# Transformer block with attention, bidirectional state-space mixing and gated feed-forward layer

A Trainium2 kernel in Tile, and a series of changes to it. Each change is traced through the code, then its result is given.

The kernel processes 512 tokens of width 1024 and keeps near-fp32 precision by splitting the operands of its projections into a high and a low `F32R` part, of whose four products `mm3()` sums three. `weights()` lists the weight blocks from `w_kv` to `w_o` in the order of use; `wload()` loads a block into a `raw` tile, `presplit()` turns it into a `whi` and a `wlo` tile of four buffers each, and `wnext()` hands out a pair while splitting ahead. `xbc()` runs under `manual_schedule`, which keeps the code's order on PE, Activation, DVE and Pool. Among its twelve projections it steps the generators `krope()` and `qrope()`, after them `zproj()`, and at both places it issues transposes from the `inner` table. Data dependencies between engines and DMAs become semaphores, and each tag's slots are reused once the last access to the earlier tile is done.

## The inputs

The reference program's inputs, by name, type and shape:

~~~text
x: float32 [1, 512, 1024]
w_in: float32 [1, 1024, 5408]
q_norm: float32 [1, 64]
k_norm: float32 [1, 64]
conv_w: float32 [1, 5, 1536]
conv_b: float32 [1, 1536]
dt_bias_f: float32 [1, 16]
dt_bias_b: float32 [1, 16]
a_log_f: float32 [1, 16]
a_log_b: float32 [1, 16]
d_skip: float32 [1, 16]
ssd_norm: float32 [1, 1024]
w_attn_proj: float32 [1, 512, 1024]
w_ssd_proj: float32 [1, 1024, 1024]
w_out: float32 [1, 1024, 1024]
norm1_pre: float32 [1, 1024]
norm1_post: float32 [1, 1024]
norm2_pre: float32 [1, 1024]
norm2_post: float32 [1, 1024]
w_gate_up: float32 [1, 1024, 5632]
w_down: float32 [1, 2816, 1024]
~~~

## The kernel

This version passes the check below. Parts that the changes do not touch are left out, as marked.

~~~python
import numpy as np
from contextlib import ExitStack
from itertools import chain
import concourse.bass as bass
import concourse.tile as tile
from concourse import mybir
F32 = mybir.dt.float32
F32R = mybir.dt.float32r
BF16 = mybir.dt.bfloat16
I32 = mybir.dt.int32
U32 = mybir.dt.uint32
AF = mybir.ActivationFunctionType
ALU = mybir.AluOpType
AX = mybir.AxisListType
PSUM = bass.MemoryType.PSUM
DRAM = bass.MemoryType.DRAM
P = 128
D = 1024
S = 512
NT = S // P
KD = D // P
HD = 64
NQ = 8
NKV = 2
DFF = 2816
NF = DFF // P
EPS = 1e-6
NG = 2
XBH = 4
KVH = (0, 1, 3)
RBK = (5, 2)
RK = 5
XAT = (0, 0, 2, 4, 6, 8, 8, 8, 8)
WARM = 9
AHEAD = 2
C_TRIF, C_TRIB, C_ID, C_DEL, C_END = 0, 128, 256, 384, 392
R_DTB, R_AL, R_D, R_QK, R_END = 0, 32, 64, 80, 336
NPLAIN = 3
class Halves:
    def __init__(self, tiles):
        self.tiles = tiles
    def __getitem__(self, at):
        p, c = at
        i = c.start // 512
        return self.tiles[i][p, c.start - 512 * i : c.stop - 512 * i]
class Block:
    def __init__(self, ctx, tc, a, out):
        self.tc, self.nc, self.a, self.out = tc, tc.nc, a, out
        self.V, self.A, self.G, self.T = tc.nc.vector, tc.nc.scalar, tc.nc.gpsimd, tc.nc.tensor
        pool = lambda name, bufs, **kw: ctx.enter_context(tc.tile_pool(name=name, bufs=bufs, **kw))
# ... lines 51 to 55 left out
        self.bp = self.early.enter_context(tc.tile_pool(name="bp", bufs=4))
        self.sp = self.early.enter_context(tc.tile_pool(name="sp", bufs=1))
        self.pp = pool("pp", 2, space=PSUM)
        self.dp = pool("dp", 1, space=DRAM)
        self.n = 0
        self.wseq, self.wraw, self.wready = self.weights(), [], []
    def nm(self, s):
        self.n += 1
        return f"{s}_{self.n}"
    SLOTS = {"x": 14, "z": 8, "q": 15, "t": 17, "e": 21}
    def slot(self, tag, shape, dt=F32, name="s"):
        pool = self.mp if tag == "t" else self.sp
        return pool.tile([P] + list(shape), dt, tag=tag, name=self.nm(name), bufs=self.SLOTS[tag])
    def const(self, shape, dt=F32, name="c"):
        n = self.nm(name)
        return self.cp.tile(list(shape), dt, tag=n, name=n)
    def tiny(self, n, name="t", dt=F32):
        return self.tp.tile([P, 16], dt, tag=name, name=self.nm(name))[:, :n]
    def ps(self, tag):
        return self.pp.tile([P, 512], F32, tag=tag, name=self.nm(tag))
    def load(self, dst, src):
        self.nc.sync.dma_start(dst, src)
    def weights(self):
        a = self.a
        for k0, kn in ((0, 3), (3, 3), (6, 2)):
            yield a["w_kv"][:, k0 : k0 + kn, :], kn * 288, "v" if k0 == 0 else "g"
        for j in range(12):
            yield a["w_xbc"][j], 1024, "g"
        for n in range(2):
            for i in range(4):
                yield a["w_z"][n, i], 1024, "g"
        for j in range(2 * KD):
            yield a["w_g"][j], 1024, "g"
        for j in range(KD):
            yield a["w_ap"][j], 512, "g"
        for j in range(KD):
            yield a["w_sp"][j], 1024, "g"
        for j in range(KD):
            yield a["w_o"][j], 1024, "gggggvvv"[j]
    def wload(self):
        c = next(self.wseq, None)
        if c is not None:
            src, n, lo = c
            raw = self.wp.tile([P, 1024], F32, tag="raw", name=self.nm("raw"))
            self.load(raw[:, :n], src)
            self.wraw.append((raw, n, lo))
    def wnext(self, ahead=AHEAD):
        while len(self.wready) <= ahead and self.presplit():
            pass
        return self.wready.pop(0)
    def presplit(self):
        if not self.wraw:
            self.wload()
        if not self.wraw:
            return False
        raw, n, lo = self.wraw.pop(0)
        e = self.V if lo == "v" else self.G
        h, l = (self.wp.tile([P, 1024], F32R, tag=s, name=self.nm(s), bufs=4) for s in ("whi", "wlo"))
        self.A.copy(h[:, :n], raw[:, :n])
        e.tensor_tensor(l[:, :n], raw[:, :n], h[:, :n].bitcast(F32), ALU.subtract)
        self.wready.append((h, l))
        return True
    def square_sum(self, dst, src, scale=1.0):
        j = self.tp.tile([P, 512], BF16, tag="junk", name=self.nm("junk"), bufs=1)
        self.A.activation(j, src, AF.Square, scale=scale, accum_out=dst)
    def row_rstd(self, ss, dst, sqrt=False):
        V = self.V
        s2 = ss.rearrange("p (t i) -> p t i", i=2)
        v = self.tiny(NT, "rv")
        V.tensor_tensor(v, s2[:, :, 0], s2[:, :, 1], ALU.add)
        V.tensor_scalar(v, v, 1.0 / D, EPS, ALU.mult, ALU.add)
        V.tensor_copy(dst, self.rsqrt(v, NT, sqrt))
        diag = self.slot("t", [NT, P], name="diag")
        for t in range(NT):
            V.tensor_scalar(diag[:, t], self.ident, dst[:, t : t + 1], None, ALU.mult)
        return diag.rearrange("p t s -> p (t s)")
    def spread(self, diag, bank, tag):
        p = self.ps(bank)
        self.T.matmul(p, self.ones, diag, start=True, stop=True)
        row = self.slot(tag, [S], name="row")
        self.A.copy(row, p)
        return row
    def mm3(self, o, lh, ll, rh, rl, first, last):
        self.T.matmul(o, ll, rh, start=first, stop=False)
        self.T.matmul(o, lh, rl, start=False, stop=False)
        self.last_mm = self.T.matmul(o, lh, rh, start=False, stop=last)
    def hilo(self, hi, lo, src):
        self.last_hi = self.A.copy(hi, src)
        self.V.tensor_tensor(lo, src, hi.bitcast(F32), ALU.subtract)
    def rsqrt(self, v, n, sqrt=False):
        V = self.V
        nv, y, t = (self.tiny(n, s) for s in ("rn", "ry", "rt"))
        V.tensor_scalar(nv, v, -0.5, None, ALU.mult)
        if sqrt:
            self.last_sqrt = self.A.activation(t, v, AF.Sqrt)
            V.reciprocal(y, t)
        return self.newton(v, nv, y, t, 1 if sqrt else 3)
    def newton(self, v, nv, y, t, steps):
        V = self.V
        if steps > 1:
            yi = y.bitcast(I32)
            V.tensor_scalar(yi, v.bitcast(I32), 1, None, ALU.arith_shift_right)
            V.tensor_scalar(yi, yi, -1, 0x5F3759DF, ALU.mult, ALU.add)
        for _ in range(steps):
            if v.shape[-1] == 1:
                V.tensor_scalar(t, y, y, nv, ALU.mult, ALU.mult)
            else:
                V.tensor_tensor(t, y, y, ALU.mult)
                V.tensor_tensor(t, t, nv, ALU.mult)
            V.scalar_tensor_tensor(y, t, 1.5, y, ALU.add, ALU.mult)
        return y
    def rms_cols(self, halves, sqrt=False, scale=1.0):
        V, A = self.V, self.A
        ss = self.tiny(2, "ss")
        for i, h in enumerate(halves):
            self.square_sum(ss[:, i : i + 1], h, scale)
            if i == 0:
                V.tensor_scalar(ss[:, 0:1], ss[:, 0:1], 1.0 / D, EPS, ALU.mult, ALU.add)
        v = self.tiny(1, "rv")
        V.tensor_scalar(v, ss[:, 1:2], 1.0 / D, ss[:, 0:1], ALU.mult, ALU.add)
        return self.rsqrt(v, 1, sqrt)
    def gain(self, name, tag):
        g = []
        for i in range(2):
            t = self.slot(tag, [512], name="gn")
            self.load(t, self.a[name][i * 512 : i * 512 + 512].partition_broadcast(P))
            g.append(t)
        return g
    def setup(self):
# ... lines 185 to 188 left out
        raws = [self.wp.tile([P, 1024], F32, tag="raw", name=self.nm("raw")) for _ in range(3)]
        raws.append(Halves([self.slot("q", [512], name="raw") for _ in range(2)]))
        wh, wl = ([self.wp.tile([P, 1024], F32R, tag=n, name=self.nm(n), bufs=4) for _ in range(4)] for n in ("whi", "wlo"))
        gcol = self.const([P, KD], name="gcol")
        self.cst = cst = self.const([P, C_END], name="cst")
        self.ident = cst[:, C_ID : C_ID + P]
        half = lambda w, k: w[k // 2][:, k % 2 * 512 : k % 2 * 512 + 512]
        for k in range(KD):
            xT.append(self.slot("t", [S], name="xT"))
            self.load(xT[k], a["xT"][k * P : k * P + P])
            if k == 0:
                self.load(gcol, a["norm1_pre"])
            self.load(half(raws, k), a["w_q"][k // 2, :, k % 2 * 512 : k % 2 * 512 + 512])
            if k == 4:
                self.load(self.ident, a["cst"][:, C_ID : C_ID + P])
# ... lines 204 to 211 left out
        with self.tc.manual_schedule(engines=engines):
# ... lines 213 to 218 left out
            for k in range(KD):
                xh.append(self.slot("q", [S], F32R, "xh"))
                xl.append(self.slot("x", [S], F32R, "xl"))
                A.mul(xh[k], xT[k], gcol[:, k : k + 1])
                A.copy(half(wh, k), half(raws, k))
                V.scalar_tensor_tensor(xl[k], xT[k], gcol[:, k : k + 1], xh[k].bitcast(F32), ALU.mult, ALU.subtract)
                last = (V if k < 1 else G).tensor_tensor(half(wl, k), half(raws, k), half(wh, k).bitcast(F32), ALU.subtract)
                for t, i in xs[XAT[k] : XAT[k + 1]]:
                    self.square_sum(ss[:, 2 * t + i : 2 * t + i + 1], x[t][i])
# ... lines 228 to 230 left out
            for k in range(KD):
                for t in range(NT):
                    tok = slice(t * P, t * P + P)
                    self.mm3(pq[t], xh[k][:, tok], xl[k][:, tok], half(wh, k), half(wl, k), k == 0, k == KD - 1)
                    if (k, t) == RBK:
                        T.matmul(rb, self.ones, diag, start=True, stop=True)
        self.hT = [[self.bp.tile([P, 4, S], F32R, tag="b8", name=self.nm("hT")) for _ in range(2)] for _ in range(2)]
        q = [self.slot("t", [512], name="q") for _ in range(NT)]
        rbs = self.slot("t", [S], name="rbs")
        first = A.copy(rbs, rb)
        for k in range(KD):
            h = self.slot("t", [S], name="h")
            V.scalar_tensor_tensor(h, xT[k], gcol[:, k : k + 1], rbs, ALU.mult, ALU.mult)
            self.hilo(*self.hk(self.hT, k), h)
            with self.tc.issue_after(first.ins):
                for _ in range(KVH.count(k)):
                    self.presplit()
            if k == XBH:
                self.early_hi = self.last_hi
        with self.tc.issue_after(self.last_hi.ins):
            for t in range(NT):
                A.mul(q[t], pq[t], self.rstd[:, t : t + 1])
        self.load(cst[:, 0:C_ID], a["cst"][:, 0:C_ID])
        self.load(cst[:, C_DEL:C_END], a["cst"][:, C_DEL:C_END])
# ... lines 255 to 268 left out
    def hk(self, T2, k, sl=slice(0, S)):
        return T2[0][k // 4][:, k % 4, sl], T2[1][k // 4][:, k % 4, sl]
    def rope_tables(self):
        V = self.V
        tab = self.slot("t", [2, NT, HD], name="tab")
        self.load(tab, self.a["rope"])
        cos, sin = tab[:, 0], tab[:, 1]
        gq = self.rows[:, R_QK : R_QK + 256].rearrange("p (i d) -> p i d", i=4)
        self.rc = self.slot("t", [2, NT, HD], name="rc")
        self.rs = self.slot("t", [2, NT, HD], name="rs")
        for j, sc in ((0, HD ** -0.5), (1, 1.0)):
            for dst, tab, gi in ((self.rc, cos, 2 * j), (self.rs, sin, 2 * j + 1)):
                V.scalar_tensor_tensor(dst[:, j], tab, sc, gq[:, gi].unsqueeze(1).to_broadcast([P, NT, HD]), ALU.mult, ALU.mult)
        self.qT = []
        self.kT = [[self.slot("q", [S], F32R, "kT") for _ in range(2)] for _ in range(NKV)]
    def head_squares(self, src, i):
        sq = self.slot("t", [512], name="sq")
        self.A.activation(sq, src, AF.Square)
        self.V.tensor_reduce(self.hr[0][:, 8 * i : 8 * i + 8], self.hv(sq), AX.X, ALU.add)
    def head_rstd(self):
        ss, nv, y, t = self.hr
        self.V.tensor_scalar(ss, ss, 1.0 / HD, EPS, ALU.mult, ALU.add)
        self.V.tensor_scalar(nv, ss, -0.5, None, ALU.mult)
        self.newton(ss, nv, y, t, 3)
        self.hr = y
    def head_rope(self, src, cos, sin, nh):
        n = nh * HD
        h3 = lambda z: z.rearrange("p (h d) -> p h d", h=nh)
        v5 = lambda z: z.rearrange("p (h e b d) -> p h e b d", h=nh, e=2, b=2)
        b1, b2 = self.slot("t", [n], name="b1"), self.slot("t", [n], name="b2")
        for b in range(2):
            self.G.tensor_tensor(v5(b2)[:, :, :, b], v5(src)[:, :, :, 1 - b], sin(b), ALU.mult)
        self.V.tensor_tensor(h3(b1), h3(src), cos, ALU.mult)
        return b1, b2
    def head_norm(self, b1, b2, nh, r):
        h = b1.rearrange("p (h d) -> p h d", h=nh)
        self.V.tensor_tensor(b1, b1, b2, ALU.add)
        self.V.tensor_tensor(h, h, r.unsqueeze(2).to_broadcast([P, nh, HD]), ALU.mult)
        return h
    def trr(self, dst, src):
        self.T.transpose(dst.bitcast(F32R), src, self.identr)
    def qrope(self, q, t):
        tab = self.rs[:, 0, t].rearrange("p (e b d) -> p e b d", e=2, b=2)
        bb = self.head_rope(q, self.rc[:, 0, t].unsqueeze(1).to_broadcast([P, NQ, HD]),
                            lambda b: tab[:, :, b].unsqueeze(1).to_broadcast([P, NQ, 2, 16]), NQ)
        yield
        r = self.head_norm(*bb, NQ, self.hr[:, 8 * t : 8 * t + 8])
        yield
        for i in range(2):
            st = self.slot("t", [4, 2, HD], F32R, "stq")
            self.hilo(st[:, :, 0], st[:, :, 1], r[:, 4 * i : 4 * i + 4])
            self.stq[t].append(st)
        yield
    def q_transposed(self, h):
        p = self.ps("sb")
        for t in range(NT):
            self.trr(p[:, t * P : t * P + P], self.stq[t][h // 4][:, h % 4].rearrange("p e d -> p (e d)"))
        qT = self.slot("q", [S], F32R, "qT")
        (self.A.copy if h % 2 else self.V.tensor_copy)(qT, p)
        self.qT.append(qT)
    def kvproj(self):
        V, A, T, a = self.V, self.A, self.T, self.a
        w = []
        for k0, kn in ((0, 3), (3, 3), (6, 2)):
            with self.tc.issue_after(self.early_hi.ins):
                h, l = self.wnext()
            for k in range(kn):
                w.append((h[:, k * 288 : k * 288 + 288], l[:, k * 288 : k * 288 + 288]))
        self.vt = self.const([P, NT, NKV * HD], name="vt")
        self.dtr = self.const([P, NT, 32], name="dtr")
        kk = self.slot("t", [NT, NKV * HD], name="k")
        pks = [self.ps(tag) for tag in ("sb", "sb", "sa", "sa")]
        for k in range(KD):
            for t, pk in enumerate(pks):
                hh, hl = self.hk(self.hT, k, slice(t * P, t * P + P))
                self.mm3(pk[:, :288], hh, hl, *w[k], k == 0, k == KD - 1)
        for t, pk in enumerate(pks):
            A.copy(kk[:, t], pk[:, :128])
            A.copy(self.vt[:, t], pk[:, 128:256])
            V.tensor_tensor(self.dtr[:, t], pk[:, 256:288], self.rows[:, R_DTB : R_DTB + 32], ALU.add)
        return kk
    def krope(self, kk):
        V, A = self.V, self.A
        cos, sin = self.slot("t", [NT, NKV, HD], name="kc"), self.slot("t", [NT, NKV, HD], name="ks")
        self.G.tensor_copy(cos, self.rc[:, 1].unsqueeze(2).to_broadcast([P, NT, NKV, HD]))
        self.G.tensor_copy(sin, self.rs[:, 1].unsqueeze(2).to_broadcast([P, NT, NKV, HD]))
        s5 = sin.rearrange("p t g (e b d) -> p (t g) e b d", e=2, b=2)
        bb = self.head_rope(kk.rearrange("p t d -> p (t d)"), cos.rearrange("p t g d -> p (t g) d"),
                            lambda b: s5[:, :, :, b], NT * NKV)
        yield
        r = self.head_norm(*bb, NT * NKV, self.hr[:, 32:40])
        yield
        for half in range(2):
            st = [self.slot("t", [4, 2, HD], F32R, "stk") for _ in range(2)]
            src = r[:, 4 * half : 4 * half + 4].unsqueeze(2).to_broadcast([P, 4, 2, HD])
            A.copy(st[0], src)
            V.tensor_tensor(st[1], src, st[0].bitcast(F32), ALU.subtract)
            self.stk.append(st)
        yield
    def k_transposed(self, half):
        V, A = self.V, self.A
        for e in range(2):
            p = self.ps("sb")
            for i in range(4):
                self.trr(p[:, i * P : i * P + P], self.stk[half][e][:, i].rearrange("p e d -> p (e d)"))
            p4 = p.rearrange("p (t g s) -> p t g s", t=2, g=2)
            for g in range(NKV):
                dst = self.kT[g][e][:, half * 256 : half * 256 + 256].rearrange("p (t s) -> p t s", t=2)
                (A.copy if g else V.tensor_copy)(dst, p4[:, :, g])
    def decays(self):
        V, A, T = self.V, self.A, self.T
        new = lambda name: self.const([P, NT, 32], name=name)
        packs = []
        def tmp(name):
            i = len(packs) % 4
            if i == 0:
                packs.append(self.slot("t", [4, NT, 32], name="dk"))
            else:
                packs.append(packs[-1])
            return packs[-1][:, i]
        x = self.dtr
# ... lines 390 to 392 left out
        A.activation(u, ax, AF.Exp, scale=-1.0)
        V.tensor_single_scalar(w, u, 1.0, ALU.add)
        A.activation(ln, w, AF.Ln)
        V.tensor_single_scalar(d, w, 1.0, ALU.subtract)
        V.tensor_single_scalar(m, d, 0.0, ALU.is_equal)
        V.tensor_tensor(d, d, m, ALU.add)
        V.reciprocal(d, d)
        V.tensor_tensor(ln, ln, u, ALU.mult)
        V.tensor_tensor(ln, ln, d, ALU.mult)
        V.tensor_tensor(m, m, u, ALU.mult)
        V.tensor_tensor(ln, ln, m, ALU.add)
        self.dt = dt = new("dt")
        V.scalar_tensor_tensor(dt, x, 0.0, ln, ALU.max, ALU.add)
        ea = self.rows[:, R_AL : R_AL + 32]
        with self.tc.issue_after(self.last_silu.ins):
# ... lines 408 to 411 left out
        adt = tmp("adt")
        V.scalar_tensor_tensor(adt, dt, -1.0, ea.unsqueeze(1).to_broadcast([P, NT, 32]), ALU.mult, ALU.mult)
        af, ab = (z.rearrange("p (c h) -> p c h", c=NT) for z in (tmp("ab").rearrange("p c h -> p (c h)")[:, i : i + 64] for i in (0, 64)))
        V.tensor_copy(af, adt[:, :, 0:16])
        V.tensor_copy(ab, adt[:, :, 16:32])
        f2 = lambda z: z.rearrange("p c h -> p (c h)")
        yield
        p = self.ps("sc")
        T.matmul(p[:, 0:64], self.cst[:, C_TRIF : C_TRIF + P], f2(af), start=True, stop=True)
# ... lines 421 to 428 left out
        A.activation(self.dec, tot, AF.Exp)
        V.tensor_tensor(tot, tot, fg, ALU.subtract)
        A.activation(self.wst, tot, AF.Exp)
        V.tensor_tensor(self.wst, self.wst, dt, ALU.mult)
        V.tensor_tensor(v, v, fg, ALU.subtract)
        stl = self.slot("t", [NT, 32, 4], F32R, "stl")
        str_ = self.slot("t", [NT, 32, 4], F32R, "str")
        one = self.ones.rearrange("p (a b) -> p a b", a=NT)
        for st, src, j, o in ((stl, v, 2, 0), (str_, fg, 0, 2)):
            V.tensor_copy(st[:, :, :, j], src)
            V.tensor_tensor(st[:, :, :, j + 1], src, st[:, :, :, j].bitcast(F32), ALU.subtract)
            V.tensor_copy(st[:, :, :, o], one)
            V.tensor_copy(st[:, :, :, o + 1], one)
        self.lT = self.const([P, NT, P], F32R, "lT")
        self.rT = self.const([P, NT, P], F32R, "rT")
        yield
        for st, dst in ((stl, self.lT), (str_, self.rT)):
            p = self.ps("sc")
            for c in range(NT):
                T.transpose(p[:, c * P : c * P + P].bitcast(F32R), st[:, c].rearrange("p r j -> p (r j)"), self.identr)
            A.copy(dst, p.rearrange("p (c s) -> p c s", c=NT))
        yield
    def xbc(self, qs, kk, z):
        V, A, T, a = self.V, self.A, self.T, self.a
        self.xs = [[self.slot("x", [512], name="xs") for _ in range(2)] for _ in range(NT)]
        self.Bt, self.BT, self.CT = [], [], []
        self.stk, self.stq = [], [[] for _ in range(NT)]
        def heads():
            self.head_squares(kk.rearrange("p t d -> p (t d)"), NT)
            self.head_rstd()
        k, q = self.krope(kk), [self.qrope(qs[t], t) for t in range(NT)]
        go = lambda g: lambda: next(g)
        tasks = {0: [heads], 1: [go(k)], 2: [go(k), go(q[0])], 3: [go(k), go(q[0]), go(q[1])],
                 4: [go(q[0]), go(q[1]), go(q[2])], 5: [go(q[1]), go(q[2]), go(q[3])], 6: [go(q[2]), go(q[3])], 7: [go(q[3])]}
        xt = lambda half, c: lambda: self.x_transposed(half, u, c)
        kt = lambda half: lambda: self.k_transposed(half)
        bt = lambda g: lambda: self.b_transposed(u[8 + g])
        qt = lambda h: lambda: self.q_transposed(h)
        inner = {5: ([], [kt(0)]), 6: ([kt(1)], [xt(0, 0)]), 7: ([xt(0, 1)], [xt(0, 2)]), 8: ([xt(0, 3)], []),
                 9: ([], [qt(0)]), 10: ([xt(1, 0), qt(1)], [xt(1, 1)]), 11: ([xt(1, 2), qt(2)], [xt(1, 3), qt(3)]),
                 12: ([qt(4), bt(0)], [qt(5), qt(6)]), 13: ([bt(1), qt(7)], [])}
        u = []
        def silu():
            self.last_silu = A.activation(u[-1], u[-1], AF.Silu)
            if len(u) > 8:
                (self.BT if len(u) < 11 else self.CT).append(u[-1])
        engines = {getattr(mybir.EngineType, n) for n in ("PE", "Activation", "DVE", "Pool")}
        with self.tc.manual_schedule(engines=engines):
            for j in range(12):
                wh, wl = self.wnext(3)
                p = self.ps(("mm", "sc")[j // 2 % 2])
                first, second = inner.get(j, ([], []))
                self.chan_major(p, wh, wl, self.hT, ks=range(4), last=False)
                for f in first:
                    f()
                self.chan_major(p, wh, wl, self.hT, ks=range(4, KD), first=False)
                for f in second:
                    f()
                un = self.slot("z" if j < 8 else "x", [S], name="u")
                A.activation(un, p, AF.Identity, bias=self.cw[:, j, 5:6], scale=self.cw[:, j, 2:3])
                if u:
                    silu()
                u.append(un)
                for k, lo_o, n, lo_i in ((0, 2, S - 2, 0), (1, 1, S - 1, 0), (3, 0, S - 1, 1), (4, 0, S - 2, 2)):
                    V.scalar_tensor_tensor(un[:, lo_o : lo_o + n], p[:, lo_i : lo_i + n], self.cw[:, j, k : k + 1],
                                           un[:, lo_o : lo_o + n], ALU.mult, ALU.add)
                for f in tasks.get(j, ()):
                    f()
            for j in (12, 13):
                for half in inner[j]:
                    next(z)
                    if len(self.CT) < 2:
                        silu()
                    for f in half:
                        f()
    def x_transposed(self, half, u, c):
        p = self.ps("sa")
        for i in range(4):
            self.T.transpose(p[:, i * P : i * P + P], u[4 * half + i][:, c * P : c * P + P], self.ident)
        self.A.copy(self.xs[c][half], p)
    def b_transposed(self, u):
        p = self.ps("sa")
        for c in range(NT):
            self.T.transpose(p[:, c * P : c * P + P], u[:, c * P : c * P + P], self.ident)
        b = self.slot("x", [NT, P], name="Bt")
        self.A.copy(b, p.rearrange("p (c n) -> p c n", c=NT))
        self.Bt.append(b)
    def chan_major(self, p, wh, wl, hT, sl=slice(0, S), ks=range(KD), first=True, last=True):
        ks = list(ks)
        for k in ks:
            hh, hl = self.hk(hT, k, sl)
            c = slice(k * P, k * P + P)
            self.mm3(p[:, sl], wh[:, c], wl[:, c], hh, hl, first and k == ks[0], last and k == ks[-1])
    def zproj(self):
        self.z = [[None, None] for _ in range(NT)]
        for n in range(2):
            w = [self.wnext(3 - i) for i in range(4)]
            for t in range(NT):
                p = self.ps("mm")
                for k in range(KD):
                    hh, hl = self.hk(self.hT, k, slice(t * P, t * P + P))
                    wh, wl = w[k // 2]
                    c = slice((k % 2) * 512, (k % 2) * 512 + 512)
                    self.mm3(p, hh, hl, wh[:, c], wl[:, c], k == 0, k == KD - 1)
                    if k == 3:
                        yield 2.6
                z = self.slot("z", [512], name="z")
                self.A.copy(z, p)
                self.z[t][n] = z
                yield 2.6
    def softmax_rows(self, h):
        V, A, T = self.V, self.A, self.T
        g = h // (NQ // NKV)
        prs = []
        for t in range(NT):
# ... lines 544 to 554 left out
            V.tensor_scalar(pr, pr, rc, None, ALU.mult)
            prs.append(pr)
        return prs
    def transpose_probs(self, prs):
        pt = []
        for k in range(NT):
            pp = self.ps("sb")
            for t in range(NT):
                self.T.transpose(pp[:, t * P : t * P + P], prs[t][:, k * P : k * P + P], self.ident)
            d = self.slot("t", [S], name="pt")
            (self.A.copy if k % 2 else self.V.tensor_copy)(d, pp)
            pt.append(d)
        return pt
    def attention(self, decays):
        self.aT = []
        prs, pts = {0: self.softmax_rows(0)}, {}
        for h in range(NQ):
            if h + 1 < NQ:
                prs[h + 1] = self.softmax_rows(h + 1)
            if h in (1, 3):
                with self.tc.issue_after(self.last_score.ins):
                    next(decays)
            yield 1.7
            pts[h] = self.transpose_probs(prs.pop(h))
            yield 1.8
            if h % 2:
                po = self.ps("sc")
                for k in range(NT):
                    for i in range(2):
                        g = (h - 1 + i) // (NQ // NKV)
                        self.T.matmul(po[i * HD : i * HD + HD, :], self.vt[:, k, g * HD : g * HD + HD], pts[h - 1 + i][k],
                                      start=k == 0, stop=k == NT - 1)
                hi, lo = self.slot("q", [S], F32R, "aTh"), self.slot("q", [S], F32R, "aTl")
                self.hilo(hi, lo, po)
                self.aT.append((hi, lo))
                yield 3.7
    def attn_proj(self):
        self.at = []
        for j in range(KD):
            wh, wl = self.wnext()
            p = self.ps("mm")
            for k in range(4):
                c = slice(k * P, k * P + P)
                self.mm3(p, wh[:, c], wl[:, c], *self.aT[k], k == 0, k == 3)
            at = self.slot("t", [S], name="at")
            self.A.copy(at, p)
            self.at.append(at)
    def spill(self, p):
        st = self.tp.tile([P, S], F32, tag="spill", name=self.nm("spill"), bufs=2)
        self.A.copy(st, p)
        n = self.nm("spd")
        d = self.dp.tile([P, S], F32, tag=n, name=n)
        self.load(d, st)
        return d
    def gates(self, js):
        for j in js:
            wh, wl = self.wnext()
            p = self.ps("mm")
            self.chan_major(p, wh, wl, self.hT)
            self.g_d[j] = self.spill(p)
            yield 5.2
    @staticmethod
    def hv(t):
        return t.rearrange("p (h d) -> p h d", h=8)
    def bch(self, t, c, d, g):
        return t[:, c, d * 16 + g * 8 : d * 16 + g * 8 + 8].unsqueeze(2).to_broadcast([P, 8, HD])
    def step(self, H, c, d, g):
        xw = self.slot("t", [512], name="xw")
        self.V.tensor_tensor(self.hv(xw), self.hv(self.xs[c][g]), self.bch(self.wst, c, d, g), ALU.mult)
        p = self.ps("sb")
        self.T.matmul(p, self.Bt[g][:, c], xw, start=True, stop=True)
        n = self.slot("t", [512], name="H")
        if H is None:
            self.A.copy(n, p)
        else:
            self.G.tensor_tensor(self.hv(n), self.hv(H), self.bch(self.dec, c, d, g), ALU.mult)
            self.V.tensor_tensor(n, n, p, ALU.add)
        return n
    def ssd_pre(self, c, g):
        V, A, T = self.V, self.A, self.T
        cc = slice(c * P, c * P + P)
        pcb = self.ps("sb")
        T.matmul(pcb[:, :P], self.BT[g][:, cc], self.CT[g][:, cc], start=True, stop=True)
        cb = self.slot("t", [2, P], name="cb")
        A.copy(cb[:, 0], pcb[:, :P])
# ... lines 640 to 646 left out
    def ssd_decay(self, c, g, b, cb):
        V, A, T = self.V, self.A, self.T
# ... lines 649 to 658 left out
        E = self.slot("t", [4, P], name="E")
# ... lines 660 to 664 left out
    def ssd_combine(self, c, g, yd, dcol, H):
        V, G, T = self.V, self.G, self.T
# ... lines 667 to 679 left out
    def ssd(self):
        V, T = self.V, self.T
# ... lines 682 to 690 left out
        pre, E = {}, {}
        def ahead(i):
            if i < len(units):
                c, g, b = units[i]
                if b == 0:
                    pre[c, g] = self.ssd_pre(c, g)
                E[i] = self.ssd_decay(c, g, b, pre[c, g][0])
# ... lines 698 to 715 left out
    def ssd_transposed(self):
        self.yT = [[self.bp.tile([P, 4, S], F32R, tag="b8", name=self.nm("yT")) for _ in range(2)] for _ in range(2)]
        for k in range(KD):
            p = self.ps(("sa", "sb")[k // 2 % 2])
            for c in range(NT):
                self.T.transpose(p[:, c * P : c * P + P], self.z[c][k // 4][:, (k % 4) * P : (k % 4) * P + P], self.ident)
            hi, lo = self.hk(self.yT, k)
            g = self.gssd[:, k : k + 1]
            self.A.mul(hi, p, g)
            self.V.scalar_tensor_tensor(lo, p, g, hi.bitcast(F32), ALU.mult, ALU.subtract)
    def y_rstd(self):
        diag = self.row_rstd(self.zss, self.rstd)
        self.ry = self.spread(diag, "sb", "t")
    def mix(self):
        V, A, G = self.V, self.A, self.G
# ... lines 731 to 751 left out
    def banks8(self):
        return [[self.ps(tag) for _ in range(2)] for tag in ("sa", "sb", "mm", "sc")]
# ... lines 754 to 756 left out
        def one(k, t, n):
            hh, hl = lhs(k)
            wh, wl = w[k]
            tok, c = slice(t * P, t * P + P), slice(n * 512, n * 512 + 512)
            self.mm3(po[t][n], hh[:, tok], hl[:, tok], wh[:, c], wl[:, c], k == 0, k == nk - 1)
# ... lines 762 to 776 left out
    def out_proj(self):
        V, A, G, T = self.V, self.A, self.G, self.T
        self.h2T = [[self.sp.tile([P, 4, S], F32R, tag="h", name=self.nm("h2T"), bufs=4) for _ in range(2)] for _ in range(2)]
        half = lambda i, t: [x[i][:, :, t * 256 : t * 256 + 256] for x in self.h2T]
        self.blk = {"A11": half(0, 0), "A12": half(1, 0), "A22": half(1, 1)}
        for n in ("R1", "R2", "R3", "R4"):
            self.blk[n] = [self.sp.tile([P, 4, 256], F32R, tag="R", name=self.nm(n), bufs=8) for _ in range(2)]
# ... lines 784 to 814 left out
        def epilogue(t, po):
# ... lines 816 to 825 left out
            d = self.dp.tile([P, D], F32, tag=n, name=n)
# ... lines 827 to 837 left out
    def product(self, dst, w, a, start):
        ah, al = self.blk[a]
        for k in range(4):
            c = slice(k * P, k * P + P)
            for i, (x, y) in enumerate(((w[1][:, c], ah), (w[0][:, c], al), (w[0][:, c], ah))):
                self.T.matmul(dst, x, y[:, k], start=start and k == 0 and i == 0, stop=k == 3 and i == 2, skip_group_check=True)
    def ffn(self, blocks2, blocks3, combine):
        V, A, G = self.V, self.A, self.G
        self.act = []
        def raws(j):
            raw = [self.wp.tile([P, 1024], F32, tag="raw", name=self.nm("raw")) for _ in range(2)]
            for i in range(2):
                self.load(raw[i], self.a["w_gu"][j, :, 2 * i : 2 * i + 2, :])
            return raw
        def prepare_plain(j):
            w = {}
            raw = raws(j)
            for n, (i, c) in {"B11": (0, 0), "B12": (0, 1), "B21": (1, 1), "B22": (1, 0)}.items():
                w[n] = hi, lo = [self.slot("t", [512], F32R, s) for s in ("ph", "pl")]
                A.copy(hi, raw[i][:, c * 512 : c * 512 + 512])
                V.tensor_tensor(lo, raw[i][:, c * 512 : c * 512 + 512], hi.bitcast(F32), ALU.subtract)
            return w
        def plainly(p, w, u, sl):
            for i in range(2):
                wh, wl = w[f"B{i + 1}{u + 1}"]
                for k in range(4):
                    c = slice(k * P, k * P + P)
                    self.mm3(p[:, sl], wh[:, c], wl[:, c], self.h2T[0][i][:, k, sl], self.h2T[1][i][:, k, sl],
                             i == 0 and k == 0, i == 1 and k == 3)
        def prepare(j):
            wgu = self.a["w_gu"][j]
            raw = self.wp.tile([P, 1024], F32, tag="raw", name=self.nm("raw"))
            b11 = self.slot("e", [512], name="b11")
            p13 = self.wp.tile([P, 1024], F32, tag="raw", name=self.nm("raw"))
# ... lines 872 to 876 left out
            w = {}
            def split(src, dst, lo):
                A.copy(dst[0], src)
                lo.tensor_tensor(dst[1], src, dst[0].bitcast(F32), ALU.subtract)
            w["B11"] = [self.slot("e", [512], F32R, "b11") for _ in range(2)]
            wide = [[self.wp.tile([P, 1024], F32R, tag=s, name=self.nm(s), bufs=4) for s in ("whi", "wlo")] for _ in range(3)]
# ... lines 883 to 894 left out
        def activate(j, up, sign, g):
            V.tensor_tensor(g, g, rb, ALU.mult)
            A.activation(g, g, AF.Silu)
            act = self.slot("t" if j < self.SLOTS["t"] else "e", [S], name="act")
            V.scalar_tensor_tensor(act, up, sign, g, ALU.mult, ALU.mult)
            self.act.append(act)
        def finish(j, w, u, x7, pw, g):
            self.product(u[:, :256], w["P1"], "R1", False)
            up = self.slot("e", [512], name="up")
            A.copy(up[:, :256], pw[:, :256])
            V.tensor_tensor(up[:, :256], up[:, :256], u[:, :256], ALU.add)
            V.tensor_tensor(up[:, 256:], x7, u[:, :256], ALU.add)
            activate(j, up, -1.0, g)
# ... lines 908 to 961 left out
    def down(self):
        V, A = self.V, self.A
# ... lines 964 to 966 left out
        def lhs(k):
            for i in range(k // 2 * 2, min(k // 2 * 2 + 4, NF), 2):
                if i not in split:
                    split[i] = hi, lo = [self.sp.tile([P, 2, S], F32R, tag="R", name=self.nm(n), bufs=8) for n in ("ach", "acl")]
                    for e in range(2):
                        A.copy(hi[:, e], self.act[i + e])
                        V.tensor_tensor(lo[:, e], self.act[i + e], hi[:, e].bitcast(F32), ALU.subtract)
            return [h[:, k % 2] for h in split[k // 2 * 2]]
# ... lines 975 to 989 left out
    def weave(main, main_us, fill, fill_us):
        done = at = 0.0
        for us in main:
            at += us
            while done / fill_us < at / main_us:
                n = next(fill, None)
                if n is None:
                    break
                done += n
        for _ in fill:
            pass
    def run(self):
# ... lines 1002 to 1019 left out
        with self.tc.tile_pool(name="lp", bufs=1, reuse_waits="tile") as self.sp:
            self.feed_forward()
    def feed_forward(self):
        with self.tc.manual_schedule(engines={mybir.EngineType.PE}):
            self.ffn(*self.out_proj())
        self.down()
def shape_constants():
    i = np.arange(P)
    c = np.zeros((P, C_END), np.float32)
    c[:, C_TRIF : C_TRIF + P] = i[:, None] <= i[None, :]
    c[:, C_TRIB : C_TRIB + P] = i[:, None] >= i[None, :]
    c[:, C_ID : C_ID + P] = i[:, None] == i[None, :]
    c[:, C_DEL : C_DEL + 8] = ((i[:, None] % 64) // 4) % 8 == np.arange(8)[None, :]
    return c
def rope_tables():
    f = np.float32
    half = HD // 2
    inv = f(10000.0) ** (-np.arange(0, half, 2, dtype=f) / f(half))
    tok = np.arange(S)
    ang = [(tok // 64).astype(f)[:, None] * inv[None], (tok % 64).astype(f)[:, None] * inv[None]]
    cos = np.concatenate([np.cos(ang[0])] * 2 + [np.cos(ang[1])] * 2, 1)
    sin = np.concatenate([-np.sin(ang[0]), np.sin(ang[0]), -np.sin(ang[1]), np.sin(ang[1])], 1)
    lay = lambda tab: tab.reshape(NT, P, HD).transpose(1, 0, 2)
    return np.stack([lay(cos), lay(sin)], 1).astype(f)
def lay_out(inputs):
# ... lines 1045 to 1048 left out
    def rows(m, n, kk):
        K, N = m.shape
        return m.reshape(K // (P * kk), kk, P, N // n, n).transpose(3, 0, 2, 1, 4).reshape(N // n, K // (P * kk), P, kk * n)
    def pairs(m):
        gt, up = m[:NF], m[NF:]
        return np.stack([gt[..., :512], up[..., :512], up[..., 512:], gt[..., 512:]], 2)
# ... lines 1055 to 1081 left out
def kernel(**inputs):
# ... lines 1083 to 1086 left out
    for n, v in lay_out(inputs).items():
        arrays[f"in_{n}"] = v
        a[n] = nc.dram_tensor(f"in_{n}", v.shape, mybir.dt.from_np(v.dtype), kind="ExternalInput").ap()
    out = nc.dram_tensor("out_0", (S, D), F32, kind="ExternalOutput").ap()
# ... lines 1091 to 1095 left out
~~~

## The check

Each version is built for the chip and then run in the instruction-level simulator with its race detector on. The run must end, and the outputs must be finite and agree with the reference within bounds. A version can fail by a data race (a PSUM bank conflict among them), a semaphore race, a deadlock, NaN or inf, wrong values, a read of memory that it has not written, or a refusal by the build. The simulator fills memory that was never written with NaN and refuses most reads of bytes that still belong to an earlier tile. Tile gives a tile its slot at its first write; tiles of one tag take their slots in the order in which the code first writes them, while other ready work may be reordered; a deadlock over slots is found when the kernel is built.

## Change 1, to the kernel above

~~~diff
--- before.py
+++ after.py
@@ -112,7 +112,11 @@
         e = self.V if lo == "v" else self.G
         h, l = (self.wp.tile([P, 1024], F32R, tag=s, name=self.nm(s), bufs=4) for s in ("whi", "wlo"))
         self.A.copy(h[:, :n], raw[:, :n])
-        e.tensor_tensor(l[:, :n], raw[:, :n], h[:, :n].bitcast(F32), ALU.subtract)
+        if lo == "d":
+            self.A.mul(l[:, :n], raw[:, :n], -1.0)
+            self.G.dma_start(l[:, :n], src, accum_op=ALU.add)
+        else:
+            e.tensor_tensor(l[:, :n], raw[:, :n], h[:, :n].bitcast(F32), ALU.subtract)
         self.wready.append((h, l))
         return True
     def square_sum(self, dst, src, scale=1.0):
@@ -313,11 +317,12 @@
                             lambda b: tab[:, :, b].unsqueeze(1).to_broadcast([P, NQ, 2, 16]), NQ)
         yield
         r = self.head_norm(*bb, NQ, self.hr[:, 8 * t : 8 * t + 8])
+        for i in range(2):
+            self.stq[t].append(self.slot("t", [4, 2, HD], F32R, "stq"))
+            self.A.copy(self.stq[t][i][:, :, 0], r[:, 4 * i : 4 * i + 4])
         yield
-        for i in range(2):
-            st = self.slot("t", [4, 2, HD], F32R, "stq")
-            self.hilo(st[:, :, 0], st[:, :, 1], r[:, 4 * i : 4 * i + 4])
-            self.stq[t].append(st)
+        for i, st in enumerate(self.stq[t]):
+            self.V.tensor_tensor(st[:, :, 1], r[:, 4 * i : 4 * i + 4], st[:, :, 0].bitcast(F32), ALU.subtract)
         yield
     def q_transposed(self, h):
         p = self.ps("sb")
~~~

The change adds to `presplit()` a branch for `lo == "d"` that forms `l` by a negated copy and an accumulating DMA, and moves the `stq` tiles and their high copies one step earlier in `qrope()`. Two things are to be checked: whether `src` is bound wherever `presplit()` reads it, and whether the 17 slots of tag "t" serve the `stq` tiles in their new order of first writes.

`wload()` appends `(raw, n, lo)` and `presplit()` unpacks those three names, so nothing in that function binds `src`. The line that reads it stands under `if lo == "d"`. `weights()` gives "v" and "g" for `w_kv`, "g" for `w_xbc`, `w_z`, `w_g`, `w_ap` and `w_sp`, and the letters of `"gggggvvv"` for `w_o`. None is "d", so `src` is never evaluated and every weight takes the `else` branch.

`tasks` steps `q[0]` at j = 2, 3, 4 and each later `q[t]` one j later. The fullest point is j = 4, where `q[2]` writes `b1` and `b2`. Still needed are `qs[2]`, `qs[3]`, `rc`, `rs`, `hr`, `b1` of `q[1]`, four `stk` and four `stq` tiles; with the new pair that is 16 of 17. At j = 5 `kt(0)` first frees two `stk` tiles, and the peak is 15. `manual_schedule` keeps code order, so freed tiles have their last reader earlier. The low halves of `q[3]` are written at j = 7, and `qt(0)` reads at j = 9.

Verdict: it passes the check.

Result: the version passed the check.

## Change 2, to the kernel above

~~~diff
--- before.py
+++ after.py
@@ -99,8 +99,8 @@
             raw = self.wp.tile([P, 1024], F32, tag="raw", name=self.nm("raw"))
             self.load(raw[:, :n], src)
             self.wraw.append((raw, n, lo))
-    def wnext(self, ahead=AHEAD):
-        while len(self.wready) <= ahead and self.presplit():
+    def wnext(self):
+        while len(self.wready) <= AHEAD and self.presplit():
             pass
         return self.wready.pop(0)
     def presplit(self):
@@ -313,7 +313,6 @@
                             lambda b: tab[:, :, b].unsqueeze(1).to_broadcast([P, NQ, 2, 16]), NQ)
         yield
         r = self.head_norm(*bb, NQ, self.hr[:, 8 * t : 8 * t + 8])
-        yield
         for i in range(2):
             st = self.slot("t", [4, 2, HD], F32R, "stq")
             self.hilo(st[:, :, 0], st[:, :, 1], r[:, 4 * i : 4 * i + 4])
@@ -357,7 +356,6 @@
                             lambda b: s5[:, :, :, b], NT * NKV)
         yield
         r = self.head_norm(*bb, NT * NKV, self.hr[:, 32:40])
-        yield
         for half in range(2):
             st = [self.slot("t", [4, 2, HD], F32R, "stk") for _ in range(2)]
             src = r[:, 4 * half : 4 * half + 4].unsqueeze(2).to_broadcast([P, 4, 2, HD])
@@ -458,15 +456,15 @@
             self.head_rstd()
         k, q = self.krope(kk), [self.qrope(qs[t], t) for t in range(NT)]
         go = lambda g: lambda: next(g)
-        tasks = {0: [heads], 1: [go(k)], 2: [go(k), go(q[0])], 3: [go(k), go(q[0]), go(q[1])],
-                 4: [go(q[0]), go(q[1]), go(q[2])], 5: [go(q[1]), go(q[2]), go(q[3])], 6: [go(q[2]), go(q[3])], 7: [go(q[3])]}
+        tasks = {0: [heads], 1: [go(k)], 2: [go(k), go(q[0])], 3: [go(q[0]), go(q[1])], 4: [go(q[1]), go(q[2])],
+                 5: [go(q[2]), go(q[3])], 6: [go(q[3])]}
         xt = lambda half, c: lambda: self.x_transposed(half, u, c)
         kt = lambda half: lambda: self.k_transposed(half)
         bt = lambda g: lambda: self.b_transposed(u[8 + g])
         qt = lambda h: lambda: self.q_transposed(h)
-        inner = {5: ([], [kt(0)]), 6: ([kt(1)], [xt(0, 0)]), 7: ([xt(0, 1)], [xt(0, 2)]), 8: ([xt(0, 3)], []),
-                 9: ([], [qt(0)]), 10: ([xt(1, 0), qt(1)], [xt(1, 1)]), 11: ([xt(1, 2), qt(2)], [xt(1, 3), qt(3)]),
-                 12: ([qt(4), bt(0)], [qt(5), qt(6)]), 13: ([bt(1), qt(7)], [])}
+        inner = {5: ([], [kt(0)]), 6: ([kt(1)], [xt(0, 0), xt(0, 1)]), 7: ([xt(0, 2), xt(0, 3)], []), 9: ([qt(0)], [qt(1)]),
+                 10: ([xt(1, 0), xt(1, 1)], [xt(1, 2), xt(1, 3)]), 11: ([qt(2), qt(3)], [bt(0)]),
+                 12: ([qt(4), qt(5)], [bt(1)]), 13: ([qt(6), qt(7)], [])}
         u = []
         def silu():
             self.last_silu = A.activation(u[-1], u[-1], AF.Silu)
@@ -475,7 +473,7 @@
         engines = {getattr(mybir.EngineType, n) for n in ("PE", "Activation", "DVE", "Pool")}
         with self.tc.manual_schedule(engines=engines):
             for j in range(12):
-                wh, wl = self.wnext(3)
+                wh, wl = self.wnext()
                 p = self.ps(("mm", "sc")[j // 2 % 2])
                 first, second = inner.get(j, ([], []))
                 self.chan_major(p, wh, wl, self.hT, ks=range(4), last=False)
@@ -494,11 +492,10 @@
                                            un[:, lo_o : lo_o + n], ALU.mult, ALU.add)
                 for f in tasks.get(j, ()):
                     f()
+            silu()
             for j in (12, 13):
                 for half in inner[j]:
                     next(z)
-                    if len(self.CT) < 2:
-                        silu()
                     for f in half:
                         f()
     def x_transposed(self, half, u, c):
@@ -522,7 +519,7 @@
     def zproj(self):
         self.z = [[None, None] for _ in range(NT)]
         for n in range(2):
-            w = [self.wnext(3 - i) for i in range(4)]
+            w = [self.wnext() for _ in range(4)]
             for t in range(NT):
                 p = self.ps("mm")
                 for k in range(KD):
~~~

The change fixes the lookahead of `wnext()` at `AHEAD`, removes one yield each from `qrope()` and `krope()`, and rearranges `tasks`, `inner` and the last `silu()`. Two things are to be checked: whether the four `whi` and `wlo` buffers serve all splits issued before the matmuls of `zproj()` release them, and whether `stq`, `stk` and `u` are complete before each transpose in `inner` reads them.

Each `wnext()` tops `wready` up to three, pops one and leaves two. After the call at j = 11 the two left are `w_z[0, 0]` and `w_z[0, 1]`. `w = [self.wnext() for _ in range(4)]` makes four calls before any matmul of `zproj()`: the first two split `w_z[0, 2]` and `w_z[0, 3]`, the last two split the first blocks of n = 1. That is six `whi` tiles against `bufs=4`.

The fifth `self.A.copy(h[:, :n], raw[:, :n])` waits for a slot of `w[0]` to `w[3]`, which the matmuls read for every `t` up to 3. The four `next(z)` calls cover t = 0 and 1, whose `p` tiles hold both "mm" slots, and t = 2 needs one back. Each is freed by `self.A.copy(z, p)`, which stands behind the fifth copy in Activation's fixed order. The circle is closed, and the build finds a deadlock.

The steps themselves are in order: `krope()` ends at j = 2 before `kt(0)` at j = 5, `q[3]` ends at j = 6 before `qt(0)` at j = 9, and `u[8]` has its `silu()` at j = 9 before `bt(0)` at j = 11.

Verdict: it deadlocks.

Result: the version deadlocked.

~~~text
DeadlockException: Deadlock detected!
Tile whi_248_1242 (needed by I-1244, InstTensorCopy from kernel.py::114) is waiting for a slot of tag 'whi' of pool 'wp' (bufs=4); all of that tag's slots are held by whi_222_1108, whi_231_1170, whi_242_1230, whi_245_1236.
Tile raw_385_1699 (needed by I-1700, InstDMACopy from kernel.py::77) is waiting for a slot of tag 'raw' of pool 'wp' (bufs=3); all of that tag's slots are held by raw_247_1240, raw_250_1246, raw_382_1693.
Tile sb_264_1320 (needed by I-1321, InstMatmult from kernel.py::309) is waiting for a slot of tag 'sb' of pool 'pp' (bufs=2); all of that tag's slots are held by sb_256_1272, sb_262_1313.
Tile mm_311_1454 (needed by I-1455, InstMatmult from kernel.py::139) is waiting for a slot of tag 'mm' of pool 'pp' (bufs=2); all of that tag's slots are held by mm_253_1252, mm_261_1300.
[cut]
~~~

## Change 3, to the kernel above

~~~diff
--- before.py
+++ after.py
@@ -85,7 +85,7 @@
             for i in range(4):
                 yield a["w_z"][n, i], 1024, "g"
         for j in range(2 * KD):
-            yield a["w_g"][j], 1024, "g"
+            yield a["w_g"][j], 1024, "d"
         for j in range(KD):
             yield a["w_ap"][j], 512, "g"
         for j in range(KD):
@@ -98,7 +98,7 @@
             src, n, lo = c
             raw = self.wp.tile([P, 1024], F32, tag="raw", name=self.nm("raw"))
             self.load(raw[:, :n], src)
-            self.wraw.append((raw, n, lo))
+            self.wraw.append((raw, n, lo, src))
     def wnext(self, ahead=AHEAD):
         while len(self.wready) <= ahead and self.presplit():
             pass
@@ -108,11 +108,15 @@
             self.wload()
         if not self.wraw:
             return False
-        raw, n, lo = self.wraw.pop(0)
+        raw, n, lo, src = self.wraw.pop(0)
         e = self.V if lo == "v" else self.G
         h, l = (self.wp.tile([P, 1024], F32R, tag=s, name=self.nm(s), bufs=4) for s in ("whi", "wlo"))
         self.A.copy(h[:, :n], raw[:, :n])
-        e.tensor_tensor(l[:, :n], raw[:, :n], h[:, :n].bitcast(F32), ALU.subtract)
+        if lo == "d":
+            self.A.mul(l[:, :n], raw[:, :n], -1.0)
+            self.G.dma_start(l[:, :n], src, accum_op=ALU.add)
+        else:
+            e.tensor_tensor(l[:, :n], raw[:, :n], h[:, :n].bitcast(F32), ALU.subtract)
         self.wready.append((h, l))
         return True
     def square_sum(self, dst, src, scale=1.0):
~~~

The change marks `w_g` as "d", so that `presplit()` forms `l` by a negated Activation copy of `raw` and an accumulating DMA of `src` from the Pool queue. Two things are to be checked: whether the copy written to `l` is exactly the negative of `h`, so that adding `src` gives the remainder, and whether that DMA runs after `A.mul` and lands before `mm3()` reads `l`.

`h` and `l` both start from `raw` on Activation and are both `F32R` tiles: `self.A.copy` writes `raw`, and `self.A.mul` writes it with the factor -1.0, which changes only the sign. The two writes therefore round the same magnitude, and `l` holds `-h`. `wload()` loaded `raw` from the `src` it appends to `wraw`, and `presplit()` unpacks all four members. With n = 1024 the sum is `src - h` in every column, the remainder that the subtraction formed.

The DMA reads and rewrites `l`, so it depends on the write by `self.A.mul`; `chan_major()` passes `wl` to `mm3()`, whose first matmul reads it and depends on the DMA. Both edges come from accesses to one tile and carry semaphores, so the DMA starts after the copy and its completion precedes the matmul. The Trainium skill's page "DMA: Bandwidth & Descriptors" ties accumulation and a cast to float32r to GpSimd, and `self.G.dma_start` issues there. Each `l` of a "d" block receives one accumulating DMA that names each element once, so no addition is lost.

Verdict: it passes the check.

Result: the version passed the check.
